# A change to a kernel

A Trainium2 kernel in Tile. Each change is traced through the code before it is run; then its result is given, and at the end why.

## The inputs

From the reference program:

~~~python
D_MODEL = 2048
BATCH = 1
SEQ = 256
DEPTH = 2
N_MIXERS = 2
N_SSD_LAYERS = (DEPTH + 1) // 2
N_DSA_LAYERS = DEPTH // 2
DN_ALPHA = (2.0 * DEPTH) ** 0.25
DN_BETA = (8.0 * DEPTH) ** -0.25
LN_EPS = 1e-5
RMS_EPS = 1e-6
SSD_EXPAND = 2
SSD_D_INNER = SSD_EXPAND * D_MODEL
SSD_HEAD_DIM = 64
SSD_N_HEADS = SSD_D_INNER // SSD_HEAD_DIM
SSD_N_GROUPS = 8
SSD_HEADS_PER_GROUP = SSD_N_HEADS // SSD_N_GROUPS
SSD_D_STATE = 128
SSD_D_CONV = 4
SSD_CHUNK = 256
SSD_CONV_DIM = SSD_D_INNER + 2 * SSD_N_GROUPS * SSD_D_STATE
SSD_IN_DIM = SSD_D_INNER + SSD_CONV_DIM + SSD_N_HEADS
SSD_NORM_GROUP = SSD_D_INNER // SSD_N_GROUPS
DSA_N_HEADS = 32
DSA_HEAD_DIM = 128
DSA_WIDTH = DSA_N_HEADS * DSA_HEAD_DIM
DSA_Q_RANK = 512
DSA_KV_RANK = 256
IDX_N_HEADS = 16
IDX_HEAD_DIM = 64
IDX_TOPK = 256
Q_BLOCK = 128
DSA_IN_DIM = DSA_Q_RANK + DSA_KV_RANK + IDX_HEAD_DIM + IDX_N_HEADS + DSA_WIDTH
kernel_name = 'hybrid_ssd_dsa_deepnorm'
~~~

The reference program's inputs, by name, type and shape:

~~~text
x: float32 [1, 256, 2048]
ssd_w_in: float32 [1, 2048, 10304]
ssd_conv_w: float32 [1, 4, 6144]
ssd_conv_b: float32 [1, 6144]
ssd_dt_bias: float32 [1, 64]
ssd_a_log: float32 [1, 64]
ssd_d_skip: float32 [1, 64]
ssd_norm_g: float32 [1, 4096]
ssd_w_out: float32 [1, 4096, 2048]
dsa_w_in: float32 [1, 2048, 4944]
dsa_q_norm_g: float32 [1, 512]
dsa_kv_norm_g: float32 [1, 256]
dsa_w_uq: float32 [1, 512, 4096]
dsa_w_uk: float32 [1, 32, 256, 128]
dsa_w_uv: float32 [1, 32, 256, 128]
dsa_w_idx_q: float32 [1, 512, 1024]
dsa_w_out: float32 [1, 4096, 2048]
ln_g: float32 [2, 2048]
ln_b: float32 [2, 2048]
~~~

## The kernel

This version passes the check below.

~~~python
import math
from contextlib import ExitStack
import concourse.bass as bass
import concourse.tile as tile
from concourse import mybir
from concourse.masks import make_identity
from concourse._compat import with_exitstack
F32 = mybir.dt.float32
F32R = mybir.dt.float32r
I32 = mybir.dt.int32
AF = mybir.ActivationFunctionType
ALU = mybir.AluOpType
PSUM = bass.MemoryType.PSUM
P = 128
T = 256
D = 2048
KT = D // P
NG = 8
NH1 = 64
NH2 = 32
NIX = 16
ALPHA = 4.0 ** 0.25
LN_EPS = 1e-5
RMS_EPS = 1e-6
ATT_SCALE = 128.0 ** -0.5
BIG = 1.5e38
GONE = -3.4e38
MAGIC = 1597463007.0
A2 = -(0.5 ** (1 / 3))
A1 = (-A2 / 2) ** (1 / 3)
A0 = -((A1 / 2) ** (1 / 3))
MAGIC1 = MAGIC + math.log2(-A0) * 2.0 ** 23 - 2.0 ** 31
PC_CONV = 0
PC_NORM = 240
PC_SKIP = 272
PC_LNG = 304
PC_LNB = 320
PC_QG = 336
PC_KVG = 340
PC_N = 342
RAW = 4
SPLIT = 4
DT_AT = 2
ON_ACT = 1
EARLY = 8
HELD = 6
LAST = 8
AHEAD = 4
class Unit:
    def __init__(self, src, width, pe):
        self.src, self.width, self.pe = src, width, pe
class Stream:
    def __init__(self, nc, wraw, whi, wlo):
        self.nc, self.wraw, self.whi, self.wlo = nc, wraw, whi, wlo
        self.units, self.starts, self.active = [], {}, []
        self.raws, self.parts, self.halfway = {}, {}, {}
        self.pos = self.ready = 0
        self.limit = 1 << 30
        self.homes = {}
    def add(self, src, width, pe):
        self.units.append(Unit(src, width, pe))
        return len(self.units) - 1
    def side(self, i, gen):
        self.starts.setdefault(i, []).append(gen)
    def load(self, i):
        if i < len(self.units):
            u = self.units[i]
            r = self.wraw.tile([P, 1024], F32, tag="raw", name=f"raw{i}")
            self.nc.sync.dma_start(r[:, :u.width], u.src)
            self.raws[i] = r
    def convert(self, i, eng, later=False):
        if i < len(self.units):
            w = self.units[i].width
            r = self.raws.pop(i)
            ph, pl = (self.homes[i],) * 2 if i in self.homes else (self.whi, self.wlo)
            h = ph.tile([P, 1024], F32R, tag="hi", name=f"hi{i}")
            l = pl.tile([P, 1024], F32R, tag="lo", name=f"lo{i}")
            self.nc.scalar.activation(h[:, :w], r[:, :w], AF.Copy)
            self.parts[i] = (h, l)
            self.halfway[i] = (l[:, :w], r[:, :w], h[:, :w].bitcast(F32))
        if not later:
            self.finish(i, eng)
    def finish(self, i, eng):
        if i in self.halfway:
            eng.tensor_sub(*self.halfway.pop(i))
        self.load(i + RAW)
    def start(self, i):
        assert i == self.ready
        self.convert(i, None, later=True)
        self.ready += 1
    def convert_to(self, end, eng=None):
        while self.ready < min(end, self.limit):
            self.convert(self.ready, eng or self.nc.vector)
            self.ready += 1
    def run(self, end):
        while self.pos < end:
            i = self.pos
            self.convert_to(i + SPLIT)
            self.units[i].pe(*self.parts.pop(i))
            self.active += [fn(*a) for fn, *a in self.starts.pop(i, [])]
            self.active = [g for g in self.active if next(g, self) is not self]
            self.pos += 1
    def drain(self):
        for g in self.active:
            for _ in g:
                pass
        self.active = []
@with_exitstack
def trunk_kernel(ctx: ExitStack, tc: tile.TileContext, x, xt, w1, wdt, dtp, prm, wo1,
                 wkv, wcq, wix, wg, wab, wo2, lnr, out):
    nc = tc.nc
    ctx.enter_context(tc.manual_schedule())
    cpool = ctx.enter_context(tc.tile_pool(name="cpool", bufs=1))
    big = ctx.enter_context(tc.tile_pool(name="big", bufs=1))
    wraw = ctx.enter_context(tc.tile_pool(name="wraw", bufs=RAW))
    whi = ctx.enter_context(tc.tile_pool(name="whi", bufs=SPLIT))
    wlo = ctx.enter_context(tc.tile_pool(name="wlo", bufs=SPLIT))
    dram = ctx.enter_context(tc.tile_pool(name="dram", bufs=1, space=bass.MemoryType.DRAM))
    p_acc = ctx.enter_context(tc.tile_pool(name="p_acc", bufs=3, space=PSUM))
    p_y = ctx.enter_context(tc.tile_pool(name="p_y", bufs=2, space=PSUM))
    p_m = ctx.enter_context(tc.tile_pool(name="p_m", bufs=2, space=PSUM))
    p_s = ctx.enter_context(tc.tile_pool(name="p_s", bufs=1, space=PSUM))
    st = Stream(nc, wraw, whi, wlo)
    v = nc.vector
    def acc_tile(name):
        return p_acc.tile([P, 512], F32, tag="acc", name=name)
    def y_tile(name):
        return p_y.tile([P, 512], F32, tag="y", name=name)
    def m_tile(name):
        return p_m.tile([P, 512], F32, tag="m", name=name)
    def s_tile(name):
        return p_s.tile([P, 512], F32, tag="s", name=name)
    xT = big.tile([P, KT, 2 * T], F32R, tag="A", name="xT")
    scr = big.tile([P, 8192], F32, tag="C", name="scr")
    xr = scr[:, 0:4096].rearrange("p (k t) -> p k t", k=KT)
    w_dt = scr[:, 4096:5120].rearrange("p (k c) -> p k c", k=KT)
    par = cpool.tile([P, PC_N], F32, tag="par", name="par")
    dtb = cpool.tile([NH1, 2], F32, tag="dtb", name="dtb")
    nc.gpsimd.dma_start(dtb, dtp)
    nc.gpsimd.dma_start(par, prm)
    ident = cpool.tile([P, P], F32, tag="ident", name="ident")
    make_identity(nc, ident)
    cmask = cpool.tile([P, 384], F32, tag="cmask", name="cmask")
    nc.gpsimd.memset(cmask, 1.0)
    for a, w in ((0, 256), (256, 128)):
        nc.gpsimd.affine_select(out=cmask[:, a:a + w], in_=cmask[:, a:a + w], pattern=[[1, w]],
                                compare_op=ALU.is_ge, fill=0.0, base=0, channel_multiplier=-1)
    sel = cpool.tile([P, 2, P], F32, tag="sel", name="sel")
    nc.gpsimd.memset(sel, 0.0)
    for k in range(2):
        nc.gpsimd.memset(sel[:, k, k:k + 1], 1.0 / 512.0)
    convh = cpool.tile([P, 240], F32, tag="convh", name="convh")
    yg = [big.tile([P, KT, 2 * T], F32R, tag="B", name="yg0"), None]
    def rsqrt(pool, dst, val, n, w, tag):
        t = pool.tile([n, w], F32, tag=tag, name=tag)
        v.tensor_scalar(dst.bitcast(I32), val.bitcast(I32), -0.5, MAGIC, op0=ALU.mult,
                        op1=ALU.add)
        for k in range(3):
            v.tensor_mul(t, dst, dst)
            v.scalar_tensor_tensor(t, t, -0.5, val, op0=ALU.mult, op1=ALU.mult)
            v.scalar_tensor_tensor(dst, t, 1.5, dst, op0=ALU.add, op1=ALU.mult)
    def rsqrt1_steps(dst, val, t):
        v.tensor_scalar(dst.bitcast(I32), val.bitcast(I32), -0.5, MAGIC1, op0=ALU.mult,
                        op1=ALU.add)
        for a in (A0, A1, A2):
            yield
            v.tensor_scalar(t, dst, dst, val, op0=ALU.mult, op1=ALU.mult)
            yield
            v.scalar_tensor_tensor(dst, t, -3.0 * a * a, dst, op0=ALU.add, op1=ALU.mult)
    def now(gen):
        for _ in gen:
            pass
    ssd = ExitStack()
    sp1 = ssd.enter_context(tc.tile_pool(name="sp1", bufs=1))
    sp2 = ssd.enter_context(tc.tile_pool(name="sp2", bufs=2))
    sp3 = ssd.enter_context(tc.tile_pool(name="sp3", bufs=3))
    acs_d = dram.tile([NH1, T], F32, tag="acs_d", name="acs_d")
    dtk = sp1.tile([P, 2, NH1], F32, tag="dtk", name="dtk")
    ask = sp1.tile([P, 2, NH1], F32, tag="ask", name="ask")
    p_dt = y_tile("p_dt")
    def small(k, n=T):
        return scr[0:NH1, 5120 + T * k:5120 + T * k + n]
    def dt_steps():
        x0, e, s, z, q, dtT, acs = (small(k) for k in range(7))
        an = small(7, 1)
        nc.scalar.activation(x0, p_dt[0:NH1, 0:T], AF.Identity, bias=dtb[:, 0:1])
        nc.scalar.activation(an, dtb[:, 1:2], AF.Exp)
        v.scalar_tensor_tensor(e, x0, -1.0, x0, op0=ALU.mult, op1=ALU.min)
        v.tensor_scalar_mul(an, an, -1.0)
        nc.scalar.activation(e, e, AF.Exp)
        v.tensor_scalar_add(s, e, 2.0)
        v.reciprocal(z, s)
        yield
        v.tensor_mul(s, e, z)
        v.tensor_mul(z, s, s)
        v.tensor_scalar_mul(q, z, 1.0 / 17.0)
        yield
        for c in (15, 13, 11, 9, 7, 5, 3):
            v.scalar_tensor_tensor(q, q, 1.0 / c, z, op0=ALU.add, op1=ALU.mult)
            if c in (11, 5):
                yield
        yield
        v.scalar_tensor_tensor(q, q, 1.0, s, op0=ALU.add, op1=ALU.mult)
        v.tensor_scalar_max(x0, x0, 0.0)
        v.scalar_tensor_tensor(dtT, q, 2.0, x0, op0=ALU.mult, op1=ALU.add)
        v.tensor_scalar_mul(x0, dtT, an)
        v.tensor_tensor_scan(acs, x0, x0, 0.0, ALU.add, ALU.bypass)
        nc.gpsimd.dma_start(acs_d, acs)
        yield
        yield
        pt = m_tile("p_dtt")
        for k, src in enumerate((dtT, acs)):
            for h in range(2):
                o = k * 128 + h * 64
                nc.tensor.transpose(pt[:, o:o + 64], src[:, h * P:(h + 1) * P],
                                    ident[0:NH1, 0:NH1])
        yield
        v.tensor_copy(dtk.rearrange("p a b -> p (a b)"), pt[:, 0:128])
        v.tensor_copy(ask.rearrange("p a b -> p (a b)"), pt[:, 128:256])
        yield
        yg[1] = big.tile([P, KT, 2 * T], F32R, tag="C", name="yg1")
        yield
    def stream_w(half, cell, name):
        def pe(h, l):
            if half == 0:
                cell["ps"] = acc_tile(name)
            ps, xs = cell["ps"], cell["x"][0]
            for k in range(8):
                kt = half * 8 + k
                nc.tensor.matmul(ps, h[:, k * P:(k + 1) * P], xs[:, kt, :], start=(kt == 0),
                                 stop=False, skip_group_check=True)
            for k in range(8):
                kt = half * 8 + k
                nc.tensor.matmul(ps[:, 0:T], l[:, k * P:(k + 1) * P], xs[:, kt, 0:T],
                                 start=False, stop=(kt == 15), skip_group_check=True)
        return pe
    def halves(dst, ps):
        nc.scalar.activation(dst, ps[:, T:2 * T], AF.Copy)
        yield
        v.tensor_add(dst, ps[:, 0:T], dst)
        yield
    G = [dict() for _ in range(NG)]
    MS = {}
    def conv_steps(g, kind, ci, cc, cell):
        ps = cell["ps"]
        acc = sp3.tile([P, T], F32, tag="cacc", name=f"ca{cc}")
        rw = sp3.tile([P, T], F32, tag="craw", name=f"cr{cc}")
        def w(k):
            return convh[:, cc * 5 + k:cc * 5 + k + 1]
        yield from halves(rw, ps)
        nc.scalar.activation(acc, rw, AF.Identity, scale=w(3), bias=w(4))
        yield
        for k in (2, 1, 0):
            d = 3 - k
            v.scalar_tensor_tensor(acc[:, d:], rw[:, :T - d], w(k), acc[:, d:],
                                   op0=ALU.mult, op1=ALU.add)
        yield
        nc.scalar.activation(rw, acc, AF.Tanh)
        yield
        if kind == "x":
            dst = sp2.tile([P, T], F32, tag="xs", name=f"xs{g}_{ci}", bufs=12)
        else:
            dst = sp1.tile([P, T], F32, tag=kind, name=f"{kind}{g}")
        v.scalar_tensor_tensor(dst, rw, 1.0, acc, op0=ALU.add, op1=ALU.mult)
        G[g][(kind, ci)] = dst
        yield
    def z_steps(g, ci, cell):
        ps = cell["ps"]
        zs = sp2.tile([P, T], F32, tag="zs", name=f"zs{g}_{ci}", bufs=4)
        yield from halves(zs, ps)
        th = sp3.tile([P, T], F32, tag="craw", name=f"zt{g}_{ci}")
        nc.scalar.activation(th, zs, AF.Tanh, scale=0.5)
        yield
        v.scalar_tensor_tensor(zs, th, 1.0, zs, op0=ALU.add, op1=ALU.mult)
        G[g][("z", ci)] = zs
        yield
    def cb_steps(g):
        pm = m_tile(f"cb{g}")
        b, c = G[g][("B", 0)], G[g][("C", 0)]
        nc.tensor.matmul(pm[:, 0:256], b[:, 0:P], c, start=True, stop=True)
        nc.tensor.matmul(pm[:, 256:384], b[:, P:T], c[:, P:T], start=True, stop=True)
        yield
        cm = sp2.tile([P, 384], F32, tag="cbm", name=f"cbm{g}")
        v.tensor_mul(cm, pm[:, 0:384], cmask)
        G[g]["cbm"] = cm
        yield
    def abc_steps(g, c):
        h = g * 8 + 2 * c
        a = sp3.tile([P, 2, T], F32, tag="abc", name=f"abc{h}")
        nc.gpsimd.dma_start(a, acs_d[h:h + 2, :].rearrange("(o h) t -> o h t", o=1)
                            .broadcast_to([P, 2, T]))
        G[g][("abc", c)] = a
        yield
    def m_steps(g, c):
        a = G[g].pop(("abc", c))
        es = []
        for k in range(2):
            hh = g * 8 + 2 * c + k
            e = sp3.tile([P, 384], F32, tag="E", name=f"E{hh}")
            for s, o in ((0, 0), (1, 256)):
                src, dst = a[:, k, s * P:T], e[:, o:o + T - s * P]
                if k < ON_ACT:
                    nc.scalar.activation(dst, src, AF.Relu, scale=-1.0, bias=ask[:, s, hh:hh + 1])
                else:
                    v.tensor_scalar(dst, src, ask[:, s, hh:hh + 1], 0.0,
                                    op0=ALU.subtract, op1=ALU.min)
            es.append(e)
        yield
        for k, e in enumerate(es):
            nc.scalar.activation(e, e, AF.Exp, scale=-1.0 if k < ON_ACT else 1.0)
        yield
        ms = []
        for k, e in enumerate(es):
            hh = g * 8 + 2 * c + k
            m = sp2.tile([P, 384], F32, tag="M", name=f"M{hh}", bufs=4)
            v.tensor_mul(m, e, G[g]["cbm"])
            ms.append(m)
        G[g][("M", c)] = ms
        yield
    def xst_steps(g, half):
        xsT = sp2.tile([P, 2, 2, P], F32, tag="xsT", name=f"xsT{g}_{half}")
        pm = m_tile(f"pxs{g}_{half}")
        for c in (0, 1):
            for s in (0, 1):
                o = (2 * s + c) * P
                nc.tensor.transpose(pm[:, o:o + P],
                                    G[g][("x", 2 * half + c)][:, s * P:(s + 1) * P], ident)
        yield
        h0 = g * 8 + 4 * half
        v.tensor_mul(xsT.rearrange("p s c (k q) -> p s (c k) q", k=2),
                     pm.rearrange("p (s h q) -> p s h q", s=2, h=4),
                     dtk[:, :, h0:h0 + 4].unsqueeze(3).broadcast_to([P, 2, 4, 64]))
        G[g][("xsT", half)] = xsT
        yield
    def y_steps(g, half):
        py = y_tile(f"y{g}_{half}")
        xsT = G[g][("xsT", half)]
        ms = [G[g].pop(("M", 2 * half + c)) for c in (0, 1)]
        for c in (0, 1):
            for s in (0, 1):
                ws = slice(s * 256, 256 + s * 128)
                for k in (0, 1):
                    ks = slice(64 * k, 64 * k + 64)
                    nc.tensor.matmul(py[ks, c * T + s * P:(c + 1) * T], xsT[:, s, c, ks],
                                     ms[c][k][:, ws], start=(c == 0 and s == 0),
                                     stop=(s == 1), skip_group_check=True)
        yield
        vts = [G[g][("x", 2 * half + c)] for c in (0, 1)]
        for c, vt in enumerate(vts):
            j = PC_SKIP + g * 4 + 2 * half + c
            v.scalar_tensor_tensor(vt, vt, par[:, j:j + 1], py[:, c * T:(c + 1) * T],
                                   op0=ALU.mult, op1=ALU.add)
            v.tensor_mul(vt, vt, G[g].pop(("z", 2 * half + c)))
        yield
        sqs = [sp2.tile([P, T], F32, tag="sq", name=f"sq{g}_{2 * half + c}", bufs=3)
               for c in (0, 1)]
        for vt, sq in zip(vts, sqs):
            nc.scalar.activation(sq, vt, AF.Square)
        yield
        if half == 0:
            nc.gpsimd.tensor_add(sqs[1], sqs[1], sqs[0])
            G[g]["sq"] = sqs[1]
            return
        for sq in sqs:
            nc.gpsimd.tensor_add(sq, sq, G[g].pop("sq"))
            G[g]["sq"] = sq
        yield
        yield
        yield
        b, k = divmod(g, 2)
        if k == 0:
            MS[b] = s_tile(f"ms{b}")
        nc.tensor.matmul(MS[b][:, 0:T], sel[:, k, :], sq, start=(k == 0), stop=(k == 1))
        yield
    def norm_steps(b):
        ms = sp1.tile([2, T], F32, tag="ms", name=f"msv{b}")
        nc.scalar.activation(ms, MS[b][0:2, 0:T], AF.Copy)
        md, rd = (dram.tile([2, T], F32, tag=t, name=f"{t}{b}") for t in ("ms_d", "rs_d"))
        nc.gpsimd.dma_start(md, ms)
        col = sp1.tile([P, 4], F32, tag="col", name=f"col{b}")
        rcl = sp1.tile([P, 4], F32, tag="rcl", name=f"rcl{b}")
        nc.gpsimd.dma_start(col, md.rearrange("g (q j) -> (g q) j", j=4))
        yield
        yield
        yield
        v.tensor_scalar_add(col, col, 4.0 * RMS_EPS)
        rsqrt(sp1, rcl, col, P, 4, "rq")
        nc.gpsimd.dma_start(rd.rearrange("g (q j) -> (g q) j", j=4), rcl)
        rb = sp1.tile([P, 2, T], F32, tag="rb", name=f"rbs{b}")
        nc.gpsimd.dma_start(rb, rd.rearrange("(o g) t -> o g t", o=1).broadcast_to([P, 2, T]))
        yield
        yield
        yield
        fts = {}
        for c in range(10):
            if c > 1:
                cc = 8 * b + c - 2
                dst = yg[cc // 16][:, cc % 16, :]
                v.tensor_sub(dst[:, T:2 * T], fts.pop(c - 2), dst[:, 0:T].bitcast(F32))
            if 0 < c < 9:
                cc = 8 * b + c - 1
                nc.scalar.activation(yg[cc // 16][:, cc % 16, 0:T], fts[c - 1], AF.Copy)
            if c < 8:
                g, cc = 2 * b + c // 4, 8 * b + c
                ft = fts[c] = sp3.tile([P, T], F32, tag="yf", name=f"yf{cc}")
                v.scalar_tensor_tensor(ft, G[g].pop(("x", c % 4)),
                                       par[:, PC_NORM + cc:PC_NORM + cc + 1],
                                       rb[:, c // 4, :], op0=ALU.mult, op1=ALU.mult)
            yield
            if b < 3:
                yield
    xcell = [xT]
    for g in range(NG):
        for kind, n in (("B", 1), ("C", 1), ("x", 4), ("z", 4)):
            for ci in range(n):
                cell = {"x": xcell}
                for half in range(2):
                    k = len(st.units)
                    i = st.add(w1[k], 1024, stream_w(half, cell, f"acc{k}"))
                if kind == "z":
                    st.side(i, (z_steps, g, ci, cell))
                else:
                    cc = {"x": g * 4 + ci, "B": 32 + g, "C": 40 + g}[kind]
                    st.side(i, (conv_steps, g, kind, ci, cc, cell))
    n_ssd = len(st.units)
    def out_proj(arr, act, name, evac, lead, tail, hold):
        cells = [{} for _ in range(4)]
        def mm(n, kb, h, l, half, part=None, cols=(0, 512), first=0):
            c0, c1 = cols
            ps = cells[n]["ps"][half][:, c0:c1] if part is None else part
            for k in range(2):
                kk = kb * 2 + k
                a = act[kk // 16][:, kk % 16, :]
                ah = a[:, half * P:(half + 1) * P]
                al = a[:, T + half * P:T + (half + 1) * P]
                hs, ls = h[:, k * 512 + c0:k * 512 + c1], l[:, k * 512 + c0:k * 512 + c1]
                nc.tensor.matmul(ps, ah, hs, start=(kk == 2 * first), stop=False)
                nc.tensor.matmul(ps, ah, ls, start=False, stop=False)
                nc.tensor.matmul(ps, al, hs, start=False, stop=(kk == 31))
        held = []
        def unit(n, kb):
            def pe(h, l):
                if kb == 0:
                    mk = (acc_tile, y_tile)[n % 2]
                    cells[n]["ps"] = [mk(f"{name}{n}_{j}") for j in range(2)]
                mm(n, kb, h, l, 0)
                if n == 3 and kb >= 16 - hold:
                    held.append((n, kb, h, l))
                    if kb == 15:
                        tail(cells[n], held, mm)
                else:
                    mm(n, kb, h, l, 1)
            i = st.add(arr[n * 16 + kb], 1024, pe)
            if kb == 15 and n < 3:
                for half in range(2):
                    st.side(i, (evac, n, half, cells[n]))
        for n in (0, 1):
            for kb in range(lead):
                unit(n, kb)
        for n in (0, 1):
            for kb in range(lead, 16):
                unit(n, kb)
        for n in (2, 3):
            for kb in range(16):
                unit(n, kb)
    L = {}
    def residual(n, half, cell):
        cs = slice(n * 512, (n + 1) * 512)
        rr = L["r"][:, half, cs]
        v.scalar_tensor_tensor(rr, L["x"][:, half, cs], ALPHA, cell["ps"][half],
                               op0=ALU.mult, op1=ALU.add)
        for k in range(2):
            v.bn_stats(L["st"][:, half, 2 * n + k, :], rr[:, k * T:(k + 1) * T])
        yield
    out_proj(wo1, yg, "o1_", residual, 12, lambda *a: L["tail1"](*a), HELD)
    n_o1 = len(st.units)
    st.limit = n_o1 + AHEAD
    st.side(DT_AT, (dt_steps,))
    for g in range(NG):
        u = 20 * g
        gap = 5 if g < 7 else 2
        st.side(u + 9, (cb_steps, g))
        st.side(u + 13, (xst_steps, g, 0))
        st.side(u + 18, (xst_steps, g, 1))
        for c in range(4):
            st.side(max(u + 5 + gap * c, 9 + c), (abc_steps, g, c))
            st.side(u + 13 + gap * c, (m_steps, g, c))
            if c % 2:
                st.side(u + 18 + max(gap * c, 2 * c), (y_steps, g, c // 2))
        if g % 2:
            st.side(u + 18 + gap * 3 + 7, (norm_steps, g // 2))
    def load_x(a, b):
        nc.sync.dma_start(xr[:, a:b, :], xt[:, a:b, :])
    def split_x(a, b):
        nc.scalar.activation(xT[:, a:b, 0:T], xr[:, a:b, :], AF.Copy)
        v.tensor_sub(xT[:, a:b, T:2 * T], xr[:, a:b, :], xT[:, a:b, 0:T].bitcast(F32))
    nc.sync.dma_start(w_dt, wdt)
    load_x(0, 2)
    load_x(2, 4)
    load_x(4, 8)
    load_x(8, 12)
    st.load(0)
    load_x(12, 16)
    for i in range(1, RAW):
        st.load(i)
    for kt in range(KT):
        nc.tensor.matmul(p_dt[0:NH1, 0:T], w_dt[:, kt, :], xr[:, kt, :],
                         start=(kt == 0), stop=(kt == KT - 1))
    split_x(0, 4)
    split_x(4, 8)
    split_x(8, 12)
    st.convert_to(1)
    split_x(12, 16)
    st.convert_to(2)
    v.tensor_scalar_mul(convh, par[:, PC_CONV:PC_CONV + 240], 0.5)
    st.run(n_ssd + 27)
    ssd.close()
    d1 = ctx.enter_context(tc.tile_pool(name="d1", bufs=1))
    between = ExitStack()
    wmore = between.enter_context(tc.tile_pool(name="wmore", bufs=6))
    for i in (-2, -1, 0, 1, 2, 3, 8, 9):
        st.homes[n_o1 + i] = wmore
    rx = big.tile([P, 4, D], F32, tag="A", name="rx")
    L["r"], L["x"] = rx[:, 0:2, :], rx[:, 2:4, :]
    x1f = [rx[:, 2 + k, 0:512].rearrange("p (j t) -> p j t", j=4) for k in range(2)]
    L["st"] = d1.tile([P, 2, 8, 6], F32, tag="st", name="st1")
    for n in range(2):
        cs = slice(n * 1024, (n + 1) * 1024)
        nc.gpsimd.dma_start(L["x"][:, :, cs], x[:, cs].rearrange("(h p) c -> p h c", p=P))
    x1_d = dram.tile([P, 2, D], F32, tag="x1_d", name="x1_d")
    def ln_stats(half):
        mv, rs, ve, t = (d1.tile([P, k], F32, tag=f"{t}{half}", name=f"{t}{half}")
                         for t, k in (("mv", 2), ("rs", 1), ("ve", 1), ("t", 1)))
        v.bn_aggr(mv, L["st"][:, half].rearrange("p a b -> p (a b)"))
        v.tensor_scalar_add(ve, mv[:, 1:2], LN_EPS)
        return mv, rs, rsqrt1_steps(rs, ve, t)
    X1 = []
    def stream_tok(kb, width, cell, name, held=None):
        def mm(kb, h, l, half):
            ps = cell["ps"][half][:, 0:width]
            for k in range(2):
                kt = kb * 2 + k
                ah = X1[0][:, kt, half * P:(half + 1) * P]
                al = X1[0][:, kt, T + half * P:T + (half + 1) * P]
                hs, ls = h[:, k * width:(k + 1) * width], l[:, k * width:(k + 1) * width]
                nc.tensor.matmul(ps, ah, hs, start=(kt == 0), stop=False)
                nc.tensor.matmul(ps, ah, ls, start=False, stop=False)
                nc.tensor.matmul(ps, al, hs, start=False, stop=(kt == 15))
        def pe(h, l):
            if kb == 0:
                cell["ps"] = [acc_tile(f"{name}{j}") for j in range(2)]
            mm(kb, h, l, 0)
            if held is None:
                mm(kb, h, l, 1)
                return
            held.append((kb, h, l))
            L["early"](kb)
            if len(held) == EARLY:
                for a in held:
                    mm(*a, 1)
                st.limit = 1 << 30
                st.convert_to(n_o1 + EARLY + 4)
        return pe
    GT = {}
    def gate_steps(h, cell):
        ps, d2 = cell["ps"], L["d2"]
        g = d2.tile([P, T], F32, tag="gate", name=f"gate{h}", bufs=12)
        yield from halves(g, ps)
        th = d2.tile([P, T], F32, tag="og", name=f"gth{h}", bufs=3)
        nc.scalar.activation(th, g, AF.Tanh, scale=0.5)
        yield
        v.scalar_tensor_tensor(g, th, 1.0, g, op0=ALU.add, op1=ALU.mult)
        GT[h] = g
        yield
    def add_gate(h):
        cell = {"x": xcell}
        for half in range(2):
            i = st.add(wg[h * 2 + half], 1024, stream_w(half, cell, f"g{h}"))
        st.side(i, (gate_steps, h, cell))
    A = {}
    def lat_norm(cell, width, g0, nt, name, dst):
        bs = d1.tile([P, 2, 6], F32, tag=name + "b", name=name + "b")
        mv = d1.tile([P, 2, 2], F32, tag=name + "m", name=name + "m")
        ss = d1.tile([P, 2], F32, tag=name + "s", name=name + "s")
        rs = d1.tile([P, 2], F32, tag=name + "r", name=name + "r")
        ps, tok = cell["ps"], A[name]
        for half in range(2):
            nc.scalar.activation(tok[:, half, :], ps[half][:, 0:tok.shape[2]], AF.Copy)
            v.bn_stats(bs[:, half], ps[half][:, 0:width])
        yield
        for half in range(2):
            v.bn_aggr(mv[:, half, :], bs[:, half])
        v.tensor_mul(ss, mv[:, :, 0], mv[:, :, 0])
        v.scalar_tensor_tensor(ss, ss, RMS_EPS, mv[:, :, 1], op0=ALU.add, op1=ALU.add)
        rsqrt(d1, rs, ss, P, 2, "sq")
        for half in range(2):
            v.tensor_scalar_mul(tok[:, half, 0:width], tok[:, half, 0:width], rs[:, half:half + 1])
        yield
        yield
        for q in range(nt // 2):
            pm = m_tile(f"{name}t{q}")
            for k in range(2):
                for half in range(2):
                    o = k * T + half * P
                    c = (2 * q + k) * P
                    nc.tensor.transpose(pm[:, o:o + P], tok[:, half, c:c + P], ident)
            yield
            for k in range(2):
                kt = 2 * q + k
                gs = par[:, g0 + kt:g0 + kt + 1]
                hi, lo = A[dst][:, kt, 0:T], A[dst][:, kt, T:2 * T]
                nc.scalar.activation(hi, pm[:, k * T:(k + 1) * T], AF.Copy, scale=gs)
                v.scalar_tensor_tensor(lo, pm[:, k * T:(k + 1) * T], gs, hi.bitcast(F32),
                                       op0=ALU.mult, op1=ALU.subtract)
            yield
    def kidx_steps(cell):
        yield
        tok, kd = A["kv"], A["kd"]
        v.tensor_scalar_mul(A["wi"], tok[:, :, 320:336], 0.25 * 0.125)
        for k in range(2):
            v.tensor_copy(kd[:, :, k * 64:(k + 1) * 64], tok[:, :, 256:320])
        yield
        yield
        pm = m_tile("kdt")
        for half in range(2):
            nc.tensor.transpose(pm[:, half * P:(half + 1) * P], kd[:, half, :], ident)
        yield
        v.tensor_copy(A["kp"], pm[:, 0:T])
        yield
    cells = {"kv": {}, "q": {}}
    held = []
    for kb in range(8):
        i = st.add(wcq[kb], 1024, stream_tok(kb, 512, cells["q"], "qp",
                                             held if kb < EARLY else None))
    st.side(i, (lat_norm, cells["q"], 512, PC_QG, 4, "q", "cqT"))
    for kb in range(8):
        i = st.add(wkv[kb], 672, stream_tok(kb, 336, cells["kv"], "kvp"))
    st.side(i, (lat_norm, cells["kv"], 256, PC_KVG, 2, "kv", "ckvT"))
    st.side(i, (kidx_steps, cells["kv"]))
    gates = iter(range(NH2))
    for _ in range(3):
        add_gate(next(gates))
    def idx_pe(q, cell):
        def pe(h, l):
            cell["ps"] = acc_tile(f"ix{q}")
            for k in range(2):
                ps = cell["ps"][:, k * T:(k + 1) * T]
                for kt in range(4):
                    o = (k * 4 + kt) * P
                    nc.tensor.matmul(ps, h[:, o:o + P], cqT[:, kt, 0:T], start=(kt == 0), stop=False)
                    nc.tensor.matmul(ps, h[:, o:o + P], cqT[:, kt, T:2 * T], start=False, stop=False)
                    nc.tensor.matmul(ps, l[:, o:o + P], cqT[:, kt, 0:T], start=False, stop=(kt == 3))
        return pe
    def idx_steps(q, cell):
        qx = A["qx"][:, q]
        nc.scalar.activation(qx.rearrange("p a b -> p (a b)"), cell["ps"], AF.Copy)
        yield
        yield
        kp = A["kp"]
        wi = A["wi"]
        sc = A["sc"]
        for k in range(2):
            c = 2 * q + k
            pj = y_tile(f"sa{c}"), m_tile(f"sb{c}")
            for a, w, b, n in ((P, T, 0, T), (0, P, T, P)):
                for j in range(2):
                    js = slice(64 * j, 64 * j + 64)
                    nc.tensor.matmul(pj[j][:, b:b + n], qx[js, k, a:w], kp[js, 0:n],
                                     start=True, stop=True, skip_group_check=True)
            yield
            for j in range(2):
                r = A["ra"][:, k, j * 384:(j + 1) * 384]
                nc.scalar.activation(r, pj[j][:, 0:384], AF.Relu)
            for j in range(2):
                r = A["ra"][:, k, j * 384:(j + 1) * 384]
                hd = 2 * c + j
                for a, b, n, h in ((128, 0, 256, 1), (0, 256, 128, 0)):
                    v.scalar_tensor_tensor(sc[:, a:a + n], r[:, b:b + n], wi[:, h, hd:hd + 1],
                                           sc[:, a:a + n], op0=ALU.mult, op1=ALU.add)
        yield
    def top_steps():
        sc = A["sc"]
        for k in range(8):
            for j, (a, b) in enumerate(((0, 128), (128, 384))):
                m8 = d2.tile([P, 8], F32, tag=f"m8{j}", name=f"m8_{k}_{j}")
                v.max(m8, sc[:, a:b])
                v.match_replace(sc[:, a:b], m8, sc[:, a:b], GONE)
            yield
        v.tensor_scalar(mb, sc, -3.2e38, -BIG, op0=ALU.is_gt, op1=ALU.mult)
        v.tensor_add(mb, mb, A["cb"])
        yield
    for q in range(4):
        cell = {}
        i = st.add(wix[q], 1024, idx_pe(q, cell))
        st.side(i, (idx_steps, q, cell))
    st.side(i + 5, (top_steps,))
    for _ in range(5):
        add_gate(next(gates))
    PR = {}
    def pair_a(p):
        def pe(h, l):
            pk, pv = acc_tile(f"k{p}"), acc_tile(f"v{p}")
            for k in range(2):
                ps = pk[:, k * T:(k + 1) * T]
                for ct in range(2):
                    o = ct * 256 + k * P
                    nc.tensor.matmul(ps, h[:, o:o + P], ckvT[:, ct, 0:T], start=(ct == 0), stop=False)
                    nc.tensor.matmul(ps, h[:, o:o + P], ckvT[:, ct, T:2 * T], start=False, stop=False)
                    nc.tensor.matmul(ps, l[:, o:o + P], ckvT[:, ct, 0:T], start=False, stop=(ct == 1))
            for s in range(2):
                ps = pv[:, s * T:(s + 1) * T]
                for ct in range(2):
                    o = 512 + ct * 256
                    ch = ckvT[:, ct, s * P:(s + 1) * P]
                    cl = ckvT[:, ct, T + s * P:T + (s + 1) * P]
                    nc.tensor.matmul(ps, ch, h[:, o:o + T], start=(ct == 0), stop=False)
                    nc.tensor.matmul(ps, ch, l[:, o:o + T], start=False, stop=False)
                    nc.tensor.matmul(ps, cl, h[:, o:o + T], start=False, stop=(ct == 1))
            PR[p] = {"pk": pk, "pv": pv}
        return pe
    def pair_b(p):
        def pe(h, l):
            pq = acc_tile(f"q{p}")
            for k in range(2):
                ps = pq[:, k * T:(k + 1) * T]
                for kt in range(4):
                    o = (k * 4 + kt) * P
                    nc.tensor.matmul(ps, h[:, o:o + P], cqT[:, kt, 0:T], start=(kt == 0), stop=False)
                    nc.tensor.matmul(ps, h[:, o:o + P], cqT[:, kt, T:2 * T], start=False, stop=False)
                    nc.tensor.matmul(ps, l[:, o:o + P], cqT[:, kt, 0:T], start=False, stop=(kt == 3))
            PR[p]["pq"] = pq
        return pe
    def evac_steps(p, names):
        for nm in names:
            t = d2.tile([P, 2, T], F32, tag="h" + nm, name=f"h{nm}{p}", bufs=3)
            nc.scalar.activation(t.rearrange("p a b -> p (a b)"), PR[p]["p" + nm], AF.Copy)
            PR[p][nm] = t
        yield
    def head_steps(h):
        p, k = divmod(h, 2)
        qT, kT, vv = PR[p]["q"][:, k, :], PR[p]["k"][:, k, :], PR[p]["v"]
        pl = y_tile(f"lg{h}")
        nc.tensor.matmul(pl[:, 0:128], qT[:, 0:P], kT[:, 0:P], start=True, stop=True)
        nc.tensor.matmul(pl[:, 128:384], qT[:, P:T], kT, start=True, stop=True)
        yield
        lg = d2.tile([P, 384], F32, tag="lg", name=f"lgs{h}")
        mx = d2.tile([P, 2], F32, tag="mx", name=f"mx{h}")
        sm = d2.tile([P, 2], F32, tag="sm", name=f"sm{h}")
        rn = d2.tile([P, 2], F32, tag="rn", name=f"rn{h}")
        parts = ((0, 0, 128), (1, 128, 384))
        for j, a, b in parts:
            v.tensor_tensor_reduce(out=lg[:, a:b], in0=pl[:, a:b], in1=mb[:, a:b],
                                   scale=-ATT_SCALE, scalar=3.0e38, op0=ALU.add, op1=ALU.min,
                                   accum_out=mx[:, j:j + 1])
        yield
        for j, a, b in parts:
            nc.scalar.activation(lg[:, a:b], lg[:, a:b], AF.Exp, scale=-1.0,
                                 bias=mx[:, j:j + 1], accum_out=sm[:, j:j + 1])
        yield
        v.reciprocal(rn, sm)
        for j, a, b in parts:
            v.tensor_scalar(lg[:, a:b], lg[:, a:b], rn[:, j:j + 1], 0.5,
                            op0=ALU.mult, op1=ALU.mult)
        yield
        yield
        pt = m_tile(f"pt{h}")
        for a in (0, 128, 256):
            nc.tensor.transpose(pt[:, a:a + 128], lg[:, a:a + 128], ident)
        yield
        prT = d2.tile([P, 384], F32, tag="prT", name=f"prT{h}")
        nc.scalar.activation(prT, pt[:, 0:384], AF.Copy)
        yield
        yield
        po = y_tile(f"o{h}")
        nc.tensor.matmul(po[:, 0:T], vv[:, 0, k * P:(k + 1) * P], prT[:, 0:256],
                         start=True, stop=False)
        nc.tensor.matmul(po[:, P:T], vv[:, 1, k * P:(k + 1) * P], prT[:, 256:384],
                         start=False, stop=True)
        yield
        og = d2.tile([P, T], F32, tag="og", name=f"og{h}", bufs=3)
        v.tensor_mul(og, po[:, 0:T], GT.pop(h))
        if h == 0:
            OG.append(big.tile([P, KT, 2 * T], F32R, tag="A", name="og0"))
        if h == 16:
            OG.append(big.tile([P, KT, 2 * T], F32R, tag="C", name="og1"))
        dst = OG[h // 16][:, h % 16, :]
        yield
        nc.scalar.activation(dst[:, 0:T], og, AF.Copy)
        yield
        v.tensor_sub(dst[:, T:2 * T], og, dst[:, 0:T].bitcast(F32))
        yield
    OG = []
    left = NH2 - 8
    for p in range(NH2 // 2):
        src = wab[2 * p]
        i = st.add(wab[2 * p], 1024, pair_a(p))
        st.side(i, (evac_steps, p, ("k", "v")))
        i = st.add(wab[2 * p + 1], 1024, pair_b(p))
        st.side(i, (evac_steps, p, ("q",)))
        st.side(i + 2, (head_steps, 2 * p))
        st.side(i + 5, (head_steps, 2 * p + 1))
        n = (left * (p + 1)) // 16 - (left * p) // 16
        for _ in range(n):
            add_gate(next(gates))
    n_heads = len(st.units)
    def residual2(n, half, cell):
        cs = slice(n * 512, (n + 1) * 512)
        rr = L["r"][:, half, cs]
        v.scalar_tensor_tensor(rr, rr, ALPHA, cell["ps"][half], op0=ALU.mult, op1=ALU.add)
        for k in range(2):
            v.bn_stats(L["st"][:, half, 2 * n + k, :], rr[:, k * T:(k + 1) * T])
        yield
    out_proj(wo2, OG, "o2_", residual2, 13, lambda *a: L["tail2"](*a), LAST)
    pts = {}
    def normed(half, between=()):
        mv, rs, steps = ln_stats(half)
        for step in between:
            next(step, None)
            next(steps, None)
        now(steps)
        for step in between:
            now(step)
        if half == 0:
            for n in range(4):
                s = L["r"][:, half, n * 512:(n + 1) * 512]
                v.tensor_scalar(s, s, mv[:, 0:1], rs, op0=ALU.subtract, op1=ALU.mult)
            return
        nm = d1.tile([P, 1], F32, tag="nm", name="nm")
        v.scalar_tensor_tensor(nm, mv[:, 0:1], -1.0, rs, op0=ALU.mult, op1=ALU.mult)
        for n in range(4):
            s = L["r"][:, half, n * 512:(n + 1) * 512]
            if n % 2:
                nc.scalar.activation(s, s, AF.Identity, scale=rs, bias=nm)
            else:
                v.tensor_scalar(s, s, mv[:, 0:1], rs, op0=ALU.subtract, op1=ALU.mult)
    def turn(half, q):
        pts[half, q] = pm = (m_tile, m_tile, s_tile, y_tile)[q](f"x1t{half}{q}")
        for j in range(4):
            kt = 4 * q + j
            nc.tensor.transpose(pm[:, j * P:(j + 1) * P], L["r"][:, half, kt * P:(kt + 1) * P],
                                ident)
    def put(half, q):
        t = x1f[q % 2]
        for j in range(4):
            kt = 4 * q + j
            gs, bs = (par[:, c + kt:c + kt + 1] for c in (PC_LNG, PC_LNB))
            nc.scalar.activation(t[:, j, :], pts[half, q][:, j * P:(j + 1) * P], AF.Identity,
                                 scale=gs, bias=bs)
        hi, lo = (X1[0][:, 4 * q:4 * q + 4, o + half * P:o + (half + 1) * P] for o in (0, T))
        if q < 2:
            v.tensor_copy(hi, t)
        else:
            nc.scalar.activation(hi, t, AF.Copy)
        yield
        v.tensor_sub(lo, t, hi.bitcast(F32))
    def tail1(cell, held, mm):
        now(residual(3, 0, cell))
        normed(0)
        X1.append(big.tile([P, KT, 2 * T], F32R, tag="B", name="x1T"))
        xcell[0] = X1[0]
        for a in held[:4]:
            mm(*a, 1)
        turn(0, 0)
        turn(0, 1)
        mm(*held[4], 1)
        turn(0, 2)
        turn(0, 3)
        mm(*held[5], 1)
        st.limit = n_o1 + EARLY + 2
        st.convert_to(n_o1 + AHEAD)
        now(put(0, 0))
        now(put(0, 1))
        st.convert_to(n_o1 + AHEAD + 1)
        now(residual(3, 1, cell))
        st.convert_to(n_o1 + 6)
        p2, p3 = put(0, 2), put(0, 3)
        def split():
            st.start(n_o1 + 6)
            st.start(n_o1 + 7)
            yield
            st.finish(n_o1 + 6, v)
        normed(1, (p2, p2, p3, p3, split()))
        st.finish(n_o1 + 7, v)
    def early(kb):
        if kb == 6:
            turn(1, 0)
            turn(1, 1)
            now(put(1, 0))
            now(put(1, 1))
        elif kb == 7:
            turn(1, 2)
            turn(1, 3)
            now(put(1, 2))
            now(put(1, 3))
            st.convert_to(n_o1 + EARLY + 2)
    L.update(tail1=tail1, early=early)
    st.run(n_o1)
    st.drain()
    sC = big.tile([P, 8192], F32, tag="C", name="sC")
    o = [0]
    def area(*shape):
        n = math.prod(shape)
        t = sC[:, o[0]:o[0] + n]
        o[0] += n
        if len(shape) == 2:
            t = t.rearrange("p (a b) -> p a b", a=shape[0])
        elif len(shape) == 3:
            t = t.rearrange("p (a b c) -> p a b c", a=shape[0], b=shape[1])
        return t
    A.update(kv=area(2, 336), q=area(2, 512), wi=area(2, NIX), kd=area(2, P),
             kp=area(T), qx=area(4, 2, T), ra=area(2, 768), sc=area(384),
             cb=area(384))
    nc.gpsimd.memset(A["cb"], 0.0)
    for a, w, b in ((0, 128, 0), (128, 256, 128)):
        nc.gpsimd.affine_select(out=A["cb"][:, a:a + w], in_=A["cb"][:, a:a + w],
                                pattern=[[-1, w]], compare_op=ALU.is_ge, fill=-BIG, base=b,
                                channel_multiplier=1)
    nc.gpsimd.tensor_copy(A["sc"], A["cb"])
    st.run(n_o1 + EARLY)
    nc.gpsimd.dma_start(x1_d, L["r"])
    st.run(n_o1 + EARLY + 2)
    between.close()
    lat = ctx.enter_context(tc.tile_pool(name="lat", bufs=1))
    ckvT = lat.tile([P, 2, 2 * T], F32R, tag="ckvT", name="ckvT")
    cqT = lat.tile([P, 4, 2 * T], F32R, tag="cqT", name="cqT")
    A.update(ckvT=ckvT, cqT=cqT)
    mb = lat.tile([P, 384], F32, tag="mb", name="mb")
    heads = ExitStack()
    d2 = L["d2"] = heads.enter_context(tc.tile_pool(name="d2", bufs=2))
    def x1_steps():
        for n in range(4):
            cs = slice(n * 512, (n + 1) * 512)
            gb = [d2.tile([P, 512], F32, tag=t, name=f"gb{n}_{t}", bufs=3) for t in ("hk", "hq")]
            for k in range(2):
                nc.gpsimd.dma_start(gb[k], lnr[k:k + 1, cs].broadcast_to([P, 512]))
            yield
            for op, w in ((v.tensor_mul, gb[0]), (v.tensor_add, gb[1])):
                for half in range(2):
                    r = L["r"][:, half, cs]
                    yield
                    op(r, r, w)
    def last(cell, held, mm):
        r, sts = L["r"], L["st"]
        def mean(half):
            mv, rs, ve, t = (d1.tile([P, k], F32, tag=f"{a}{half}", name=f"{a}{half}")
                             for a, k in (("mv", 2), ("rs", 1), ("ve", 1), ("t", 1)))
            v.bn_aggr(mv, sts[:, half].rearrange("p a b -> p (a b)"))
            v.tensor_scalar_add(ve, mv[:, 1:2], LN_EPS)
            return mv, rs, rsqrt1_steps(rs, ve, t)
        def cut(half, n):
            cs = slice(n * 512, (n + 1) * 512)
            return r[:, half, cs], gbf[:, 0, cs], gbf[:, 1, cs]
        def center(half, n, mv):
            s, g, _ = cut(half, n)
            v.scalar_tensor_tensor(s, s, mv[:, 0:1], g, op0=ALU.subtract, op1=ALU.mult)
        def scale(half, n, rs):
            s, _, b = cut(half, n)
            v.scalar_tensor_tensor(s, s, rs, b, op0=ALU.mult, op1=ALU.add)
            cs = slice(n * 512, (n + 1) * 512)
            nc.sync.dma_start(out[half * P:(half + 1) * P, cs], s)
        def normed2(half):
            mv, rs, steps = mean(half)
            for n in range(4):
                next(steps, None)
                next(steps, None)
                center(half, n, mv)
            now(steps)
            for n in range(4):
                scale(half, n, rs)
        part = m_tile("part")
        k = len(held) - 4
        for a in held[:k]:
            mm(*a, 1)
        for a in held[k:]:
            mm(*a, 1, cols=(0, 256))
        for a in held[k:]:
            mm(*a, 1, part=part[:, 0:256], cols=(256, 512), first=held[k][1])
        c3 = r[:, 1, 1536:2048]
        now(residual2(3, 0, cell))
        normed2(0)
        v.scalar_tensor_tensor(c3, c3, ALPHA, cell["ps"][1], op0=ALU.mult, op1=ALU.add)
        v.bn_stats(sts[:, 1, 6, :], c3[:, 0:256])
        v.tensor_add(c3[:, 256:512], c3[:, 256:512], part[:, 0:256])
        v.bn_stats(sts[:, 1, 7, :], c3[:, 256:512])
        normed2(1)
    L["tail2"] = last
    st.run(n_heads)
    fin = big.tile([P, 4, D], F32, tag="B", name="fin")
    L["r"], gbf = fin[:, 0:2, :], fin[:, 2:4, :]
    nc.gpsimd.dma_start(fin[:, 0:2, :], x1_d)
    st.side(n_heads + 7, (x1_steps,))
    nc.gpsimd.dma_start(gbf, lnr[2:4, :].rearrange("(o h) t -> o h t", o=1).broadcast_to([P, 2, D]))
    st.run(n_heads + 40)
    heads.close()
    wmore = ctx.enter_context(tc.tile_pool(name="wlast", bufs=4))
    for i in range(len(st.units) - 4, len(st.units)):
        st.homes[i] = wmore
    st.run(len(st.units))
    st.drain()
def _arrays(i):
    import numpy as np
    def blocks(w, cols):
        k, n = w.shape
        w = w.reshape(k // 256, 2, P, n // cols, cols).transpose(3, 0, 2, 1, 4)
        return w.reshape(-1, P, 2 * cols)
    def columns(w):
        n = w.shape[1]
        return w.reshape(2, 8, P, n // P, P).transpose(3, 0, 2, 1, 4).reshape(-1, P, 1024)
    def chan(a):
        a = a.reshape((-1, P) + a.shape[1:])
        return np.swapaxes(a, 0, 1).reshape(P, -1)
    x = i["x"].reshape(T, D)
    w_in = i["ssd_w_in"][0]
    z, xs, bc = w_in[:, :4096], w_in[:, 4096:8192], w_in[:, 8192:10240]
    order = []
    for g in range(NG):
        order += [bc[:, g * P:(g + 1) * P], bc[:, 1024 + g * P:1024 + (g + 1) * P],
                  xs[:, g * 512:(g + 1) * 512], z[:, g * 512:(g + 1) * 512]]
    conv = np.concatenate([i["ssd_conv_w"][0].T, i["ssd_conv_b"][0][:, None]], 1)
    prm = np.concatenate([
        chan(conv), chan(i["ssd_norm_g"][0]), chan(np.repeat(i["ssd_d_skip"][0], 64)),
        chan(i["ln_g"][0]), chan(i["ln_b"][0]), chan(i["dsa_q_norm_g"][0]),
        chan(i["dsa_kv_norm_g"][0])], 1)
    d_in = i["dsa_w_in"][0]
    def pairs(w, nk):
        return w.reshape(nk, P, 16, 256).transpose(2, 1, 0, 3)
    uk, uv = (i[n][0].transpose(1, 0, 2).reshape(256, 4096) for n in ("dsa_w_uk", "dsa_w_uv"))
    wa = np.concatenate([pairs(uk, 2).reshape(16, P, 512), pairs(uv, 2).reshape(16, P, 512)], 2)
    wb = i["dsa_w_uq"][0].reshape(4, P, 16, 2, P).transpose(2, 1, 3, 0, 4).reshape(16, P, 1024)
    wix = i["dsa_w_idx_q"][0].reshape(4, P, 4, 2, P).transpose(2, 1, 3, 0, 4).reshape(4, P, 1024)
    return {
        "x": x,
        "xt": x.T.reshape(KT, P, T).transpose(1, 0, 2),
        "w1": columns(np.concatenate(order, 1)),
        "wdt": w_in[:, 10240:].reshape(KT, P, NH1).transpose(1, 0, 2),
        "dtp": np.stack([i["ssd_dt_bias"][0], i["ssd_a_log"][0]], 1),
        "prm": prm,
        "wo1": blocks(i["ssd_w_out"][0], 512),
        "wkv": blocks(d_in[:, 512:848], 336),
        "wcq": blocks(d_in[:, :512], 512),
        "wix": wix,
        "wg": columns(d_in[:, 848:]),
        "wab": np.stack([wa, wb], 1).reshape(32, P, 1024),
        "wo2": blocks(i["dsa_w_out"][0], 512),
        "lnr": np.concatenate([i["ln_g"][0:1], i["ln_b"][0:1], i["ln_g"][1:2], i["ln_b"][1:2]], 0),
    }
def kernel(**inputs):
    import numpy as _np
    import concourse.bacc as _bacc
    import concourse.tile as _tile
    from concourse import mybir as _mybir
    from concourse.bass_utils import run_bass_kernel_spmd as _run
    nc = _bacc.Bacc("TRN2", target_bir_lowering=False, num_devices=1)
    arrays, args = {}, []
    for name, a in _arrays({k: _np.asarray(a) for k, a in inputs.items()}).items():
        a = _np.ascontiguousarray(a)
        arrays[f"in_{name}_dram"] = a
        args.append(nc.dram_tensor(f"in_{name}_dram", a.shape, _mybir.dt.from_np(a.dtype), kind="ExternalInput").ap())
    args.append(nc.dram_tensor("out_0_dram", (T, D), _mybir.dt.float32, kind="ExternalOutput").ap())
    with _tile.TileContext(nc) as tc:
        trunk_kernel(tc, *args)
    r = _run(nc, [arrays], core_ids=[0])
    return r.results[0]["out_0_dram"].reshape(1, T, D)
~~~

## The check

Each version is built for the chip and then run in the instruction-level simulator with its race detector on. The run must end, and the outputs must be finite and agree with the reference within bounds. A version can fail by a data race, a semaphore race, a deadlock, NaN or inf, wrong values, a read of memory that it has not written, or a refusal by the build. The simulator fills memory that was never written with NaN and refuses most reads of bytes that still belong to an earlier tile. Tile gives a tile its slot at its first write; tiles of one tag take their slots in the order in which the code first writes them, while other ready work may be reordered; a deadlock over slots is found when the kernel is built. The race detector takes semaphore waits and drains, with what follows from them, as order. Queue order serves between TensorE's matmuls and transposes, except in the row-tile case below; on another engine it does not order a compute instruction's write after an earlier compute instruction's read, whatever the distance. It also counts as data races, when nothing orders them, two engines on one PSUM bank and 32-partition quadrant, reads included; two matmuls from different row tiles of one tiling mode into one bank and quadrant; and two Pool instructions in which different Q7 cores both read or both write the same 16 partitions, the cores being counted from each operand's start partition. A wait on an engine's compute instruction covers its earlier compute instructions. Most reads of SBUF or PSUM bytes last written under another tensor's name are refused, padding included.

## Change 1, to the kernel above

~~~diff
--- before.py
+++ after.py
@@ -286,7 +286,7 @@
         yield
     def abc_steps(g, c):
         h = g * 8 + 2 * c
-        a = sp3.tile([P, 2, T], F32, tag="abc", name=f"abc{h}")
+        a = sp3.tile([P, 2, T], F32, tag="abc", name=f"abc{h}", bufs=2)
         nc.gpsimd.dma_start(a, acs_d[h:h + 2, :].rearrange("(o h) t -> o h t", o=1)
                             .broadcast_to([P, 2, T]))
         G[g][("abc", c)] = a
@@ -296,7 +296,7 @@
         es = []
         for k in range(2):
             hh = g * 8 + 2 * c + k
-            e = sp3.tile([P, 384], F32, tag="E", name=f"E{hh}")
+            e = sp2.tile([P, 384], F32, tag="M", name=f"M{hh}", bufs=8)
             for s, o in ((0, 0), (1, 256)):
                 src, dst = a[:, k, s * P:T], e[:, o:o + T - s * P]
                 if k < ON_ACT:
@@ -309,13 +309,9 @@
         for k, e in enumerate(es):
             nc.scalar.activation(e, e, AF.Exp, scale=-1.0 if k < ON_ACT else 1.0)
         yield
-        ms = []
-        for k, e in enumerate(es):
-            hh = g * 8 + 2 * c + k
-            m = sp2.tile([P, 384], F32, tag="M", name=f"M{hh}", bufs=4)
-            v.tensor_mul(m, e, G[g]["cbm"])
-            ms.append(m)
-        G[g][("M", c)] = ms
+        for e in es:
+            v.tensor_mul(e, e, G[g]["cbm"])
+        G[g][("M", c)] = es
         yield
     def xst_steps(g, half):
         xsT = sp2.tile([P, 2, 2, P], F32, tag="xsT", name=f"xsT{g}_{half}")
@@ -332,45 +328,41 @@
                      dtk[:, :, h0:h0 + 4].unsqueeze(3).broadcast_to([P, 2, 4, 64]))
         G[g][("xsT", half)] = xsT
         yield
-    def y_steps(g, half):
-        py = y_tile(f"y{g}_{half}")
-        xsT = G[g][("xsT", half)]
-        ms = [G[g].pop(("M", 2 * half + c)) for c in (0, 1)]
-        for c in (0, 1):
+    def y_steps(g):
+        pys = [y_tile(f"y{g}_{half}") for half in range(2)]
+        for c in range(4):
+            py, o = pys[c // 2], (c % 2) * T
+            xsT, m = G[g][("xsT", c // 2)], G[g].pop(("M", c))
             for s in (0, 1):
                 ws = slice(s * 256, 256 + s * 128)
                 for k in (0, 1):
                     ks = slice(64 * k, 64 * k + 64)
-                    nc.tensor.matmul(py[ks, c * T + s * P:(c + 1) * T], xsT[:, s, c, ks],
-                                     ms[c][k][:, ws], start=(c == 0 and s == 0),
+                    nc.tensor.matmul(py[ks, o + s * P:o + T], xsT[:, s, c % 2, ks],
+                                     m[k][:, ws], start=(c % 2 == 0 and s == 0),
                                      stop=(s == 1), skip_group_check=True)
         yield
-        vts = [G[g][("x", 2 * half + c)] for c in (0, 1)]
-        for c, vt in enumerate(vts):
-            j = PC_SKIP + g * 4 + 2 * half + c
-            v.scalar_tensor_tensor(vt, vt, par[:, j:j + 1], py[:, c * T:(c + 1) * T],
-                                   op0=ALU.mult, op1=ALU.add)
-            v.tensor_mul(vt, vt, G[g].pop(("z", 2 * half + c)))
-        yield
-        sqs = [sp2.tile([P, T], F32, tag="sq", name=f"sq{g}_{2 * half + c}", bufs=3)
-               for c in (0, 1)]
-        for vt, sq in zip(vts, sqs):
-            nc.scalar.activation(sq, vt, AF.Square)
-        yield
-        if half == 0:
-            nc.gpsimd.tensor_add(sqs[1], sqs[1], sqs[0])
-            G[g]["sq"] = sqs[1]
-            return
-        for sq in sqs:
-            nc.gpsimd.tensor_add(sq, sq, G[g].pop("sq"))
-            G[g]["sq"] = sq
+        total = None
+        for half in range(2):
+            vts = [G[g][("x", 2 * half + c)] for c in (0, 1)]
+            for c, vt in enumerate(vts):
+                j = PC_SKIP + g * 4 + 2 * half + c
+                v.scalar_tensor_tensor(vt, vt, par[:, j:j + 1],
+                                       pys[half][:, c * T:(c + 1) * T], op0=ALU.mult, op1=ALU.add)
+                v.tensor_mul(vt, vt, G[g].pop(("z", 2 * half + c)))
+            yield
+            for c, vt in enumerate(vts):
+                sq = sp2.tile([P, T], F32, tag="sq", name=f"sq{g}_{2 * half + c}", bufs=3)
+                nc.scalar.activation(sq, vt, AF.Square)
+                if total is not None:
+                    nc.gpsimd.tensor_add(sq, sq, total)
+                total = sq
         yield
         yield
         yield
         b, k = divmod(g, 2)
         if k == 0:
             MS[b] = s_tile(f"ms{b}")
-        nc.tensor.matmul(MS[b][:, 0:T], sel[:, k, :], sq, start=(k == 0), stop=(k == 1))
+        nc.tensor.matmul(MS[b][:, 0:T], sel[:, k, :], total, start=(k == 0), stop=(k == 1))
         yield
     def norm_steps(b):
         ms = sp1.tile([2, T], F32, tag="ms", name=f"msv{b}")
@@ -483,12 +475,12 @@
         st.side(u + 13, (xst_steps, g, 0))
         st.side(u + 18, (xst_steps, g, 1))
         for c in range(4):
-            st.side(max(u + 5 + gap * c, 9 + c), (abc_steps, g, c))
+            at = u + 5 + gap * c if g < 7 else u + (5, 9, 14, 16)[c]
+            st.side(max(at, 9 + c), (abc_steps, g, c))
             st.side(u + 13 + gap * c, (m_steps, g, c))
-            if c % 2:
-                st.side(u + 18 + max(gap * c, 2 * c), (y_steps, g, c // 2))
+        st.side(u + 16 + gap * 3, (y_steps, g))
         if g % 2:
-            st.side(u + 18 + gap * 3 + 7, (norm_steps, g // 2))
+            st.side(u + 18 + gap * 3 + 5, (norm_steps, g // 2))
     def load_x(a, b):
         nc.sync.dma_start(xr[:, a:b, :], xt[:, a:b, :])
     def split_x(a, b):
~~~

### Trace

1. Hunks in order.
   - `abc_steps`: tag `abc` in `sp3` goes from 3 slots to `bufs=2`.
   - `m_steps`, first part: `e` leaves tag `E` for tag `M` in `sp2`, 8 slots.
   - `m_steps`, last part: the mask product is written in place and `es` is stored under `("M", c)`.
   - `y_steps`: one generator per group, with both `y` PSUM tiles at once, four `c` passes, a chained `sq`/`total`, and a last matmul reading `total`.
   - Schedule: the `abc` starts for g = 7 are `u + (5, 9, 14, 16)[c]`, `y_steps` starts at `u + 16 + gap*3`, and `norm_steps` starts 2 units earlier.

2. Timing rule. `run` calls `pe`, appends the generators starting at i, then advances every active one once. A generator started at i therefore makes its n-th advance at unit i+n-1. Group g has u = 20g. The gap is 5 for g < 7 and 2 for g = 7 (u = 140).

3. Does `abc` with two slots ask for a slot whose release comes later in the program? Writes are at u+5, 10, 15, 20 and the reads in the first part of `m_steps` at u+13, 18, 23, 28.
   - c = 2 at u+15 needs c = 0, read at u+13. c = 3 at u+20 needs c = 1, read at u+18. The next group's c = 0 at u+25 needs c = 2, read at u+23. Its c = 1 at u+30 needs c = 3, read at u+28.
   - First trip, g = 0: starts are 9, 10, 15, 20 by `max(at, 9 + c)`; 15 follows 13.
   - Last trip, g = 7: starts are 145, 149, 154, 156 and the m reads 153, 155, 157, 159. Unit 145 needs the g = 6 c = 2 read at 143; 149 needs 148; 154 needs 153; 156 needs 155. Each DMA precedes its own reader.
   Every release is traced before its request, so the shorter ring holds.

4. Is `acs_d` written before unit 9? `dt_steps` starts at 2; its sixth advance, unit 7, issues `nc.gpsimd.dma_start(acs_d, acs)`. `ask` is copied at unit 10 and first read at 13. Both come first, and the DRAM tile's dependence is tracked.

5. Tag `M`. A group takes eight tiles, at u+13, 18, 23, 28, two each. The Exp is one unit later and `v.tensor_mul(e, e, G[g]["cbm"])` two later, so c = 3 is stored at u+30. `y_steps` pops all four at u+31. The next group's first M tile is written at u+33, after the matmuls at u+31. For g = 7 the writes are at 153, 155, 157, 159, stores end at 161, and y pops at 162; the g = 6 matmuls were at 151. Eight slots exactly cover one group, and the next group starts after them.

6. Is every byte of `e` written before Exp reads it? s = 0 writes `e[:, 0:256]` and s = 1 writes `e[:, 256:384]`. For k = 0 ACT computes relu(ask - a), then Exp with scale -1; for k = 1 DVE gives min(a - ask, 0), then Exp with scale 1. The in-place product is elementwise over equal shapes in SBUF, legal on VectorE. `cbm` is written at u+10 and last read at u+30; the next group's write, also at u+30, takes the second slot. Coverage is complete.

7. Space. Per partition, `abc` goes from 6 to 4 KiB, `E` from 4.5 to 0, `M` from 6 to 12. The sum falls from 16.5 to 16 KiB, so no space is added.

8. PSUM tag `y`, two banks. `y_steps` now takes both at u+31. DVE reads half 0 at u+32 and half 1 at u+33. The next request is at u+51. `p_dt` was read at unit 2. For g = 7 the tiles are written at 162 and read at 163 and 164; the out projection's n = 1 asks for y tiles at unit 160+12 = 172. No hold is left open across a request. PE writes and DVE reads of a bank are separated by Tile's tracked dependences.

9. Accumulation flags. Each half has its own bank. c%2 = 0, s = 0 has start on partitions 0-63 and again on 64-127. The Trainium skill's PSUM page says a first matmul clears the bank's bits only in the quadrants written, so the two k do not disturb each other. c%2 = 1, s = 0 then finds columns 256-511 clear and overwrites; s = 1 adds on o+128:o+256. The operands `xsT[:, s, c % 2, ks]` and `m[k][:, ws]` have widths 64 and 256 or 128, matching the output. Each contracts all 128 rows, so no separate row tiles arise. The result matches the former indexing.

10. `xsT`, two slots. Written by DVE at u+14 and u+19, read at u+31. The next group writes at u+34. For g = 7 the writes are at 154 and 159; g = 6 read at 151. Slots are free each time.

11. `zs`, four slots: z0 and z1 are held longer now. Writes start at u+13, 15, 17, 19. Reads by `v.tensor_mul(vt, vt, ...)` come at u+32 (z0, z1) and u+33 (z2, z3). The next group's z0 is written at u+33 and needs z0, read at u+32, one unit earlier. Next z1 at u+35 and z2 at u+37 follow too. For g = 7: z0 at 153 against the g = 6 read at 152. Its z3 is stored at 162 and popped at 164. The tightest pair is one unit apart, in the right direction.

12. `sq`, three slots, four tiles per group. sq0 is total. sq1 is squared, then Pool adds sq0. sq2 adds sq1. sq3 takes sq0's slot after that Pool read, and adds sq2. Is the chain safe on Pool, whose successive instructions are no barrier? All operands start at partition 0, so each core handles its own 16 partitions, and Tile tracks the read after write. `total` is sq3, the sum of all four squares. It is read by the matmul at u+37; the next sq comes at u+53.

13. `norm_steps` moved earlier. For odd g it starts at u+38; the k = 1 matmul is at u+37. For g = 7 it starts at 140+18+6+5 = 169; y's seventh advance is 168. MS[b] is complete before its copy by one unit. The next MS begins at u+57, after the read at u+38, so the single `s` bank is free.

14. `xs`, 12 slots. Norm reads start at u1+44 and go by 2. Group 3's x0 to x3 are written at u1+50 to 56 and need the reads at 44 to 50. For g = 7, writes at 150 to 156 follow reads at 144 to 150. The final norm's passes run 175 to 184, before `st.run(n_ssd + 27)` ends at unit 186 and `ssd.close()`. The projection first reads cc = 24 at unit 184; its low part is written at 177. cc = 31's low part is written at 184, read at 187.

15. Weighing: no fault was found. The riskiest new access is the ACT write of the next group's z0 into a `zs` slot held until the merged `y_steps` multiplies. It is closed by the half 0 line `v.tensor_mul(vt, vt, G[g].pop(("z", 2 * half + c)))` at u+32, against u+33. The M ring is next, with u+31 against u+33. The forecast is that the version runs to the end with the same values.

Verdict before the run: it passes the check (chance of passing: 93 in 100).

### Result

The version passed the check. It also gave the right result on a Trainium2 chip.

## Why change 1 passed

A near version deadlocked:

~~~text
DeadlockException: Deadlock detected!
Tile sq6_3_5304 (needed by I-5305, InstActivation from kernel.py::355) is waiting for a slot of tag 'sq' of pool 'sp2' (bufs=3); all of that tag's slots are held by sq6_0_5246, sq6_1_5248, sq6_2_5301.
Tile abc62_5183 (needed by I-5184, InstDMACopy from kernel.py::290) is waiting for a slot of tag 'abc' of pool 'sp3' (bufs=2); all of that tag's slots are held by abc58_5026, abc60_5099.
Tile raw162_5315 (needed by I-5316, InstDMACopy from kernel.py::69) is waiting for a slot of tag 'raw' of pool 'wraw' (bufs=4); all of that tag's slots are held by raw158_5142, raw159_5189, raw160_5226, raw161_5273.
[cut]
~~~

From that version to this one:

~~~diff
--- before.py
+++ after.py
@@ -476,5 +476,6 @@
         st.side(u + 18, (xst_steps, g, 1))
         for c in range(4):
-            st.side(max(u + 5 + gap * c, 9 + c), (abc_steps, g, c))
+            at = u + 5 + gap * c if g < 7 else u + (5, 9, 14, 16)[c]
+            st.side(max(at, 9 + c), (abc_steps, g, c))
             st.side(u + 13 + gap * c, (m_steps, g, c))
         st.side(u + 16 + gap * 3, (y_steps, g))
~~~

The easiest place to break was the two-slot `abc` ring in group 7, where `m_steps` runs at units 153, 155, 157 and 159. The line `u + (5, 9, 14, 16)[c]` puts the loads at 145, 149, 154 and 156. The third follows the first tile's read at 153, and the fourth follows the second's at 155.

In the near version, `u + 5 + gap * c` gives 145, 147, 149 and 151. The message then closes a cycle, whose chain is inferred from the code:
- `abc62` (c = 3, unit 151) waits for a slot held by `abc58` and `abc60`. `abc58` is released only after the reads at 155.
- That DMA heads the Pool queue. The Pool add that reads `sq6_0`, traced at 153, stands behind it.
- The Square into `sq6_3`, at 154, waits for a slot of three, all held by `sq6_0`, `sq6_1` and `sq6_2`.
- The ACT read of `abc58`, at 155, comes after that Square.

`raw162` is likely downstream, since conversions use the blocked ACT. `abc60` got its slot because the read at 153 precedes the blocked Square.

The rule, where the order is pinned as by this kernel's `tc.manual_schedule()`: a slot request must not stand ahead, on an in-order queue, of work its release needs. The one line changed between the versions ties the message to this spacing. The chip run passed too.

The trace in hindsight. The forecast was right. Step 3 decided it: it ran group 7's loads against the reads and found "154 needs 153; 156 needs 155", which recount correctly. It did not show what an early load would block, namely the Pool adds of step 12, but its order is enough to exclude the cycle. Step 15 ranked the `zs` write as riskiest, while the near version's run points to `abc`, whose last two loads also have a margin of one unit. The result settles the slot rings of steps 3, 5, 10, 11, 12 and 14, the `y` banks and accumulation flags of steps 8 and 9, and the earlier `norm_steps` of step 13.

To carry over. When a tile ring is cut and its loads share an in-order queue with other work, check each load against the read that frees its slot, especially in a group whose spacing differs, and see what queued work a waiting load would hold back.
